# A change to a kernel

A Trainium2 kernel in raw Bass. Each change is traced through the code before it is run; then its result is given, and at the end why.

## The inputs

From the reference program:

~~~python
D_MODEL = 2048
BATCH = 1
SEQ = 256
DEPTH = 1
CHUNK = 64
Q_BLOCK = 128
MIX_WIDTH = D_MODEL
MLA_HEADS = 8
MLA_Q_RANK = 512
MLA_KV_RANK = 256
MLA_NOPE_DIM = 128
MLA_ROPE_DIM = 64
MLA_V_DIM = 128
FOX_HEADS = 8
FOX_HEAD_DIM = 128
D_FF = 5632
MACARON_WEIGHT = 0.5
ROPE_THETA = 10000.0
EPS = 1e-6
N_MOD = 9
FOX_WIDTH = FOX_HEADS * FOX_HEAD_DIM
IN_SIZES = (MLA_Q_RANK, MLA_KV_RANK, MLA_ROPE_DIM, FOX_WIDTH, FOX_WIDTH, FOX_WIDTH, FOX_HEADS)
IN_WIDTH = sum(IN_SIZES)
IN_OFFSETS = tuple(int(v) for v in np.cumsum(IN_SIZES)[:-1])
kernel_name = "hybrid_mla_fox_macaron_adaln_block"
_drawn_inputs = setup_inputs
def setup_inputs(seed: int = 0) -> dict:
    key = jax.random.key(seed)
    ks = jax.random.split(key, 32)
    f32 = jnp.float32
    L, D = DEPTH, D_MODEL
    def w(k, shape, fan_in, mult=1.0):
        return jax.random.normal(k, shape, f32) * (mult * fan_in ** -0.5)
    def gain(k, dim):
        return 1.0 + 0.05 * jax.random.normal(k, (L, dim), f32)
    return {
        "x": jax.random.normal(ks[0], (BATCH, SEQ, D), f32),
        "c": jax.random.normal(ks[1], (BATCH, D), f32),
        "w_ada": w(ks[2], (L, D, N_MOD * D), D, 0.5),
        "b_ada": 0.02 * jax.random.normal(ks[3], (L, N_MOD * D), f32),
        "g_ffn1_pre": gain(ks[4], D),
        "g_ffn1_post": gain(ks[5], D),
        "w1_gate": w(ks[6], (L, D, D_FF), D),
        "w1_up": w(ks[7], (L, D, D_FF), D),
        "w1_down": w(ks[8], (L, D_FF, D), D_FF),
        "g_mix_pre": gain(ks[9], D),
        "g_mix_post": gain(ks[10], D),
        "w_in": w(ks[11], (L, D, IN_WIDTH), D),
        "b_forget": jax.random.uniform(ks[12], (L, FOX_HEADS), f32, 1.0, 4.0),
        "g_q_a": gain(ks[13], MLA_Q_RANK),
        "w_uq": w(ks[14], (L, MLA_Q_RANK, MLA_HEADS * (MLA_NOPE_DIM + MLA_ROPE_DIM)), MLA_Q_RANK),
        "g_kv_a": gain(ks[15], MLA_KV_RANK),
        "w_ukv": w(ks[16], (L, MLA_KV_RANK, MLA_HEADS * (MLA_NOPE_DIM + MLA_V_DIM)), MLA_KV_RANK),
        "w_o": w(ks[17], (L, MIX_WIDTH, D), MIX_WIDTH),
        "g_ffn2_pre": gain(ks[18], D),
        "g_ffn2_post": gain(ks[19], D),
        "w2_gate": w(ks[20], (L, D, D_FF), D),
        "w2_up": w(ks[21], (L, D, D_FF), D),
        "w2_down": w(ks[22], (L, D_FF, D), D_FF),
    }
def setup_inputs(seed=0):
    import zlib
    import numpy as np
    out = dict(_drawn_inputs(seed))
    spreads = {}
    factors = {'g_ffn1_pre': 5.306,
     'g_ffn1_post': 6.992,
     'g_mix_pre': 3.447,
     'g_mix_post': 3.882,
     'g_q_a': 8.0,
     'g_kv_a': 6.447,
     'g_ffn2_pre': 5.647,
     'g_ffn2_post': 8.0}
    for name, (base, spread) in spreads.items():
        noise = np.random.default_rng([zlib.crc32(name.encode()), seed]).standard_normal(out[name].shape)
        drawn = base * np.exp(spread * noise) if base else spread * noise
        out[name] = __import__('jax').numpy.asarray(drawn.astype(out[name].dtype))
    for name, factor in factors.items():
        out[name] = (out[name] * factor).astype(out[name].dtype)
    return out
~~~

## The kernel

This version passes the check below. Parts that the changes do not touch are left out, as marked.

~~~python
from contextlib import ExitStack
import numpy as np
import concourse.bass as bass
from concourse import mybir
F32 = mybir.dt.float32
F32R = mybir.dt.float32r
BF16 = mybir.dt.bfloat16
ALU = mybir.AluOpType
ACT = mybir.ActivationFunctionType
AX_X = mybir.AxisListType.X
P = 128
SEQ = 256
TT = SEQ // P
D = 2048
KD = D // P
FF = 5632
Q_RANK, KV_RANK = 512, 256
NOPE, ROPE, DV = 128, 64, 128
HEADS = 8
CHUNK = 64
EPS = 1e-6
N_MOD = 9
IN_WIDTH = Q_RANK + KV_RANK + ROPE + 3 * HEADS * P + HEADS
NB = 512
FB = FF // NB
DB = D // NB
QK = NOPE + ROPE
MLA_SCALE = float(QK) ** -0.5
FOX_SCALE = float(P) ** -0.5
MASKED = -1e38
C_ID, C_TRI, C_ONE = 0, P, 2 * P
C_COS, C_SIN = 3 * P, 3 * P + TT * ROPE // 2
C_ALL = 3 * P + TT * ROPE
G_PRE = {"ffn1": 144, "mix": 176, "ffn2": 208}
G_POST = {"ffn1": 160, "mix": 192, "ffn2": 224}
G_QA, G_KV = 240, 244
V_ROWS = 246
RING = 8
HI_RING = 4
START_RING = 7
BY_PE = (1, 3, 7, 10, 13)
WIDE = NB // (2 * DB)
OPEN = 8
OPEN_FF = OPEN // 2
GROUPS = [(8, 12, 0), (12, 20, 4), (20, 24, 0), (24, 32, 4), (32, 36, 0)]
WOVEN = "WW" + 8 * "AW" + "AAW" + 36 * "AW" + "AAW"
def pattern(n_w, ada_after):
    seq = []
    for u in range(n_w):
        seq.append(("W", u))
        for _ in range(ada_after.count(u)):
            seq.append(("A", sum(k == "A" for k, _ in seq)))
    return seq
def woven(text):
    return [(kind, text[:n].count(kind)) for n, kind in enumerate(text)]
class Block:
    def __init__(self, at, seq, products):
        self.r, self.w, self.a, self.g = at["r"], at["w"], at["a"], at["g"]
        self.seq = seq
        self.nw = sum(k == "W" for k, _ in seq)
        self.na = len(seq) - self.nw
        at["r"] += len(seq)
        at["w"] += self.nw
        self.w_end = at["w"]
        at["a"] += self.na
        at["g"] += products
    def r_of(self, u):
        return self.r + self.seq.index(("W", u))
    def quarter(self, u):
        return (self.a + u) // 8, (self.a + u) % 8
def make_plan():
    at = dict(r=0, w=0, a=0, g=0)
# ... lines 73 to 86 stand in the diff
    pl["ukv"] = [Block(at, pattern(1, []), 1) for _ in range(4)]
    pl["wo"] = [Block(at, pattern(8, after), 1)
                for after in ([1, 2, 3, 4], [1, 3, 4, 5, 6, 7], [1, 3, 4, 5, 6, 7], [])]
    pl["gu2"] = [Block(at, gu_ada0 if b == 0 else gu_ada if b < 4 else gu, 2) for b in range(FB)]
    pl["down2"] = [Block(at, pattern(22, []), 1) for _ in range(DB)]
    assert at["a"] == 8 * N_MOD * DB
    order = [kind for blocks in sorted(pl.values(), key=lambda v: v[0].r) for b in blocks for kind, _ in b.seq]
    assert len(order) == at["r"]
    tp, owner = {}, []
    def fills(name, n, by):
        tp[name] = len(owner)
        owner.extend((by * n)[:n])
    for f in ("1", "2"):
        fills("mod" + f, 8 if f == "1" else 4, "a" if f == "1" else "va")
        fills("hid" + f, 2 * (FB - 1), "v")
        fills("gate" + f, 4, "a")
        fills("hidlast" + f, 2, "v")
        if f == "1":
            fills("modmix", 4, "va")
            fills("qa", 2, "v")
            fills("kv", 1, "v")
            fills("kpe", 1, "v")
            fills("qr", 2, "v")
            fills("pt", 2 * HEADS, "a")
            fills("gatemix", 4, "a")
    taken = [(o, owner[:n + 1].count(o)) for n, o in enumerate(owner)]
    return pl, tp, taken, order
def build(nc, A, const, out):
    pl, tp, taken, order = make_plan()
    ctx = ExitStack()
    with ctx:
        def sb(name, shape, dt=F32):
            return ctx.enter_context(nc.sbuf_tensor(name, shape, dt))
        def sem(name):
            return ctx.enter_context(nc.semaphore(name))
        mod = sb("mod", [P, N_MOD * KD])
        a_col = sb("a_col", [P, KD])
        g_col = sb("g_col", [P, KD])
        ada_sum = sb("ada_sum", [P, 2 * DB])
        part_sum = sb("part_sum", [P, 12 * 4 * DB])
        c_col = sb("c_col", [P, 2, KD])
        ssq = sb("ssq", [P, TT, DB])
        with nc.sbuf_tensor("raw", [P, RING, 2, NB], F32) as raw:
            pass
        w_lo = sb("w_lo", [P, RING, 2, NB], F32R)
        w_hi = sb("w_hi", [P, HI_RING, 2, NB], F32R)
        x = sb("x", [P, TT, D])
        y = sb("y", [P, TT, D])
        s = sb("s", [P, TT, NB])
        acc = sb("acc", [P, 2, NB])
        tmp = sb("tmp", [P, 2, NB])
        h_hi = sb("h_hi", [P, KD, SEQ], F32R)
        h_lo = sb("h_lo", [P, KD, SEQ], F32R)
        with ExitStack() as mix:
            def mx(name, shape, dt=F32):
                return mix.enter_context(nc.sbuf_tensor(name, shape, dt))
            qa_hi = mx("qa_hi", [P, Q_RANK // P, SEQ], F32R)
            qa_lo = mx("qa_lo", [P, Q_RANK // P, SEQ], F32R)
            ka_hi = mx("ka_hi", [P, KV_RANK // P, SEQ], F32R)
            ka_lo = mx("ka_lo", [P, KV_RANK // P, SEQ], F32R)
            fqk = mx("fqk", [P, 2 * HEADS, SEQ])
            fv = mx("fv", [P, TT, HEADS * P])
            v_mla = mx("v_mla", [P, TT, HEADS * DV])
            qnT = mx("qnT", [P, HEADS, SEQ])
            knT = mx("knT", [P, HEADS, SEQ])
            qrT = mx("qrT", [P, HEADS // 2, SEQ])
            krT = mx("krT", [P, 2, SEQ])
            sel = mx("sel", [P, HEADS, P])
            sel_b = mx("sel_b", [P, HEADS, P], BF16)
            lf = mx("lf", [P, TT, P])
            cumT = mx("cumT", [P, SEQ], BF16)
        chunk = SEQ
        with ExitStack() as start:
            start_acc = start.enter_context(nc.sbuf_tensor("start_acc", [P, 2, 2, NB], F32))
            start.enter_context(nc.sbuf_tensor("start_gap", [P, 8 * chunk], F32))
            part = [start.enter_context(nc.sbuf_tensor("part0", [P, OPEN_FF, TT, NB], F32))]
            start_raw = start.enter_context(nc.sbuf_tensor("start_raw", [P, START_RING, 2, NB], F32))
            part.append(start.enter_context(nc.sbuf_tensor("part1", [P, OPEN_FF, TT, NB], F32)))
        hid_hi = sb("hid_hi", [P, FF // P, SEQ], F32R)
        hid_lo = sb("hid_lo", [P, FF // P, SEQ], F32R)
        cst = sb("cst", [P, C_ALL])
        msk = sb("msk", [P, 3, P], BF16)
        gather = sb("gather", [P, DB, P])
# ... lines 170 to 194 left out
        mps = ctx.enter_context(nc.psum_tensor("mps", [P, 2, NB], F32))
# ... lines 196 to 261 left out
        XN = {"ffn1": 0, "mix": DB, "ffn2": 2 * DB}
# ... lines 263 to 271 left out
        RUNS = {"gu1": ((OPEN_FF, FB - 4 - OPEN_FF), (FB - 4, 1), (FB - 3, 1), (FB - 2, 1), (FB - 1, 1)), "gu2": ((1, 1), (2, 2), (4, 1), (5, FB - 5))}
        def start_weight(w):
            for b in pl["pre"] + pl["gu1"]:
# ... lines 275 to 300 left out
        block = ctx.enter_context(nc.Block())
        @block.sync
        def _(sp):
# ... lines 304 to 349 left out
            for kind, n in woven(WOVEN):
# ... lines 351 to 354 left out
            for b in pl["gu1"][:OPEN_FF]:
                stream(b, lambda u: start_unit(b.w + u))
            for f, gu, down in (("1", "gu1", "down1"), ("2", "gu2", "down2")):
# ... lines 358 to 376 left out
                for b in range(8):
                    at, cols = (0, NB) if b == 0 else (kv0, kvn) if b == 1 else (Q_RANK + kvn + (b - 2) * NB, NB)
                    stream(pl["win"][b], unit_of(w_in, cols, at))
                    if b == 4:
                        sp.wait_ge(w_used, pl["down1"][-1].w_end)
# ... lines 382 to 410 left out
            for n in range(2 + DB):
# ... lines 412 to 414 left out
            sp.wait_ge(out_stored, 16 * (2 + DB))
        @block.scalar
        def _(act):
# ... lines 418 to 437 left out
            def normalise(k, tiles=(1,)):
                act.wait_ge(ref_ready, k + 1)
                for h in range(DB):
# ... lines 441 to 516 left out
            def branch_end(b, k_y, half, k_x=None, following=None):
                warm_root()
                for t in range(TT):
# ... lines 520 to 524 left out
                    nc.scalar.activation(s[:, t, :], pair[b.g % 2][:, t, :], ACT.Square,
                                         accum_out=ssq[:, t, DB - 1:DB]).then_inc(sq_ready, 1)
# ... lines 527 to 567 left out
            for v in range(4 * OPEN):
# ... lines 569 to 577 left out
                elif at % 2 == 0:
# ... lines 579 to 581 left out
                    silu(pl["gu1"][at // 2], t_prev=t0 if at else None, w=2)
# ... lines 583 to 589 left out
            for f, gu, down in (("1", "gu1", "down1"), ("2", "gu2", "down2")):
# ... lines 591 to 726 left out
        def _(dve):
# ... lines 728 to 735 left out
            def ada_unit(b, n, a, i=0, per=0):
# ... lines 737 to 752 left out
                if j0 == 7:
# ... lines 754 to 757 left out
                    at = bass.ds(plus((base + q - first) * 4 * DB, i, 4 * DB if per else 0), 4 * DB)
# ... lines 759 to 770 left out
            def run(b, tasks=None, i=0, per=0, per_w=0, start=0, stop=None, n=NB, before=None):
                a = b.seq.index(("W", start)) if start else 0
                z = b.seq.index(("W", stop)) if stop else len(b.seq)
                for at in range(a, z):
                    kind, u = b.seq[at]
                    if kind == "A":
                        ada_unit(b, at, u, i, per)
                        continue
                    if before is not None:
                        before(u)
                    if tasks and u in tasks:
                        tasks[u]()
                    lo_unit(b, u, i, per, per_w, n)
            def mod_columns(g):
                first, end, _ = GROUPS[g]
                c = slice(DB * first, DB * end)
                dve.wait_ge(sum_ready, g + 1)
                nc.vector.tensor_tensor(mod[:, c], mps[:, 0, 0:DB * (end - first)], col[:, c], ALU.add).then_inc(mod_ready, 1)
# ... lines 789 to 830 left out
            def modulate(name, shift, b):
# ... lines 832 to 848 left out
                def weights(u):
                    run(b, start=u, stop=u + 1)
                for h in range(DB - 1):
# ... lines 852 to 854 left out
                normalise_tile0(DB - 1)
# ... lines 856 to 870 left out
                run(b, start=7)
# ... lines 872 to 901 left out
            def branch_end(b, k, gate, gate_fill, following=None):
                dve.wait_ge(t_taken["a"], taken[gate_fill][1])
                last = slice((DB - 1) * NB, DB * NB)
                for t in range(TT):
                    of_t = slice(t, t + 1)
                    power(k + t, D, DB, of_t)
# ... lines 908 to 923 left out
            def small_tiles():
                dve.wait_ge(small_landed, SMALL)
                nc.vector.tensor_copy(msk[:, 0, :], ident)
                for q in range(DB):
# ... lines 928 to 930 left out
                dve.wait_ge(cols_full, 1)
                nc.vector.tensor_copy(col[:], mps[:, 1, 0:V_ROWS]).then_inc(setup, 1)
                dve.wait_ge(setup, 1)
            for n in range(KD):
                if n in BY_PE:
                    continue
                if n == 5:
                    small_tiles()
                if n == 9:
                    power(N_X0, D, 2)
                if n == 11:
                    refine(N_X0)
                start_ada(n)
            def quarter_columns(e):
                dve.wait_ge(start_sum, e + 1)
                k = slice(DB * e, DB * (e + 1))
                of = lambda v: v[:, 0:2 * KD].rearrange("p (v k) -> p v k", v=2)[:, :, k]
                if e == 0:
                    sums = mps[:, 0, :].rearrange("p (v k n) -> p v k n", v=2, k=DB)[:, :, :, 0]
                else:
                    sums = ada_sum[:, :].rearrange("p (v k) -> p v k", v=2)
                    for v in range(2):
                        nc.vector.tensor_reduce(ada_sum[:, v * DB:(v + 1) * DB],
                                                mps[:, v, :].rearrange("p (c k) -> p c k", c=DB), AX_X, ALU.add)
                    dve.drain()
                nc.vector.tensor_tensor(of(mod), sums, of(col), ALU.add)
                dve.drain()
                nc.vector.scalar_tensor_tensor(a_col[:, k], mod[:, KD:2 * KD][:, k], 1.0,
                                               col[:, G_PRE["ffn1"]:G_PRE["ffn1"] + KD][:, k],
                                               ALU.add, ALU.mult).then_inc(gain_ready, 1)
                dve.drain()
            quarter_columns(0)
            for kind, n in woven(WOVEN):
                if kind == "A":
                    start_ada(KD + n)
                    continue
                turn, place = divmod(n, 2 * OPEN)
                if place == 1 and turn:
                    quarter_columns(turn)
                lo_unit(pre, n)
                if place == 1 and turn:
                    lo_piece("mod1", 2 * turn, h_hi, h_lo)
                    lo_piece("mod1", 2 * turn + 1, h_hi, h_lo)
                if turn == 0 and place < 2:
                    lo_piece("mod1", place, h_hi, h_lo)
            quarter_columns(3)
            run(pl["gu1"][0], stop=1)
            lo_piece("mod1", 6, h_hi, h_lo)
            lo_piece("mod1", 7, h_hi, h_lo)
            for n, b in enumerate(pl["gu1"][:OPEN_FF]):
                run(b, {3: lambda: hidden(pl["gu1"][n - 1])} if n else None, start=0 if n else 1)
                if n:
                    lo_hid(tp["hid1"] + 2 * (n - 1), TH["hid1"] + 2 * (n - 1), 4 * (n - 1))
            for f, gu, down in (("1", "gu1", "down1"), ("2", "gu2", "down2")):
                first, th = pl[gu][0], TH["hid" + f]
                pre_v = 0 if f == "1" else 6
                if f == "2":
                    power(N_XM, D, 2)
                    refine(N_XM)
                    modulate("mod2", shift, first)
                for start, count in RUNS[gu]:
                    before, b, at = pl[gu][start - 1], pl[gu][start], 2 * (start - 1)
                    with dve.Fori(0, count) as i:
                        def last_block():
                            hidden(before, i, 16, 1)
                        def last_hidden():
                            lo_hid(tp["hid" + f] + at, th + at, (i + (start - 1)) * 4, i, 2)
                        run(b, {4: last_block, 7: last_hidden}, i, len(b.seq), 16)
                b0, last = pl[down][0], pl[gu][-1]
                dve.drain()
                mod_columns(0 if f == "1" else 4)
                dve.drain()
                gate_columns(pre_v + 2, G_POST["ffn" + f], 0.5)
                lo_unit(b0, 0)
                lo_unit(b0, 1)
                hidden(last)
                lo_hid(tp["hidlast" + f], th + 2 * (FB - 1), 4 * (FB - 1))
                k_y = N_Y1 if f == "1" else N_Y2
                fills = [tp["gate" + f] + j for j in range(DB)]
                for n, b in enumerate(pl[down]):
                    def last_down(n=n):
                        if n:
                            evac_y(pl[down][n - 1], k_y, n - 1, gate_ffn, fills[n - 1])
                            if f == "1" and n in (1, 3):
                                mod_columns(n // 2 + 1)
                    run(b, {4: last_down}, start=2 if n == 0 else 0)
                if f == "2":
                    branch_end(pl[down][-1], k_y, gate_ffn, fills[-1])
                    break
                dve.drain()
                shift = gain_columns(3, G_PRE["mix"])
                branch_end(pl[down][-1], k_y, gate_ffn, fills[-1], pl["win"][0])
                win = pl["win"]
                power(N_X1, D, 2)
                refine(N_X1)
                modulate("modmix", shift, win[0])
                def take_qa():
                    b = win[0]
                    refine(N_QA)
                    for t in range(TT):
                        ins = nc.vector.tensor_scalar(y[:, t, 0:Q_RANK], pair[b.g % 2][:, t, :], rstd[:, t:t + 1],
                                                      None, ALU.mult)
                    ins.then_inc(evac[b.g % 2], 1)
                def take_kv():
                    b = win[1]
                    bank = pair[b.g % 2]
                    dve.wait_ge(forget_landed, 16)
                    nc.vector.tensor_copy(kpe[:, 0, :, 0:ROPE], bank[:, :, KV_RANK:KV_RANK + ROPE])
                    nc.vector.tensor_tensor(fz[:, 1], bank[:, :, KV_RANK + ROPE:KV_RANK + ROPE + HEADS],
                                            fz[:, 0, 0:1, :].to_broadcast([P, TT, HEADS]), ALU.add)
                    refine(N_KV)
                    for t in range(TT):
                        ins = nc.vector.tensor_scalar(y[:, t, Q_RANK:Q_RANK + KV_RANK], bank[:, t, 0:KV_RANK],
                                                      rstd[:, t:t + 1], None, ALU.mult)
                    ins.then_inc(evac[b.g % 2], 1)
                    dve.drain()
                    nc.vector.scalar_tensor_tensor(fz[:, 2], fz[:, 1], -1.0, fz[:, 1], ALU.mult,
                                                   ALU.max).then_inc(fz_v, 1)
                def rotate(x1, x2, o1, o2, cos, sin, shape):
                    dve.drain()
                    size = shape[1] * shape[2]
                    part = [tmp[:, k // 2, (k % 2) * size:(k % 2 + 1) * size].rearrange("p (a b) -> p a b", a=shape[1])
                            for k in range(4)]
                    for k, (u, v) in enumerate(((x1, cos), (x2, sin), (x1, sin), (x2, cos))):
                        nc.vector.tensor_tensor(part[k], u, v, ALU.mult)
                    dve.drain()
                    nc.vector.tensor_tensor(o1, part[0], part[1], ALU.subtract)
                    return nc.vector.tensor_tensor(o2, part[2], part[3], ALU.add)
                half = ROPE // 2
                cos = cst[:, C_COS:C_COS + TT * half].rearrange("p (t e) -> p t e", t=TT)
                sin = cst[:, C_SIN:C_SIN + TT * half].rearrange("p (t e) -> p t e", t=TT)
                def copy_fill(n, dst, rows=P, width=2):
                    dve.wait_ge(t_full, n + 1)
                    src = tps[0:rows, n % 2, 0:width * SEQ]
                    if width > 1:
                        src = src.rearrange("p (c t) -> p c t", c=width)
                    nc.vector.tensor_copy(dst, src).then_inc(t_taken["v"], 1)
                def before_unit(n, u):
                    if u == 2 and n == 4:
                        dve.wait_ge(t_full, tp["kpe"] + 1)
                        for k, rows in enumerate((slice(0, ROPE), slice(ROPE, P))):
                            ins = nc.vector.tensor_copy(krT[rows, k, :], tps[rows, tp["kpe"] % 2, 0:SEQ])
                        ins.then_inc(t_taken["v"], 1)
                    gain_qa, gain_kv = col[:, G_QA:G_QA + 4], col[:, G_KV:G_KV + 2]
                    if (n, u) == (1, 5):
                        power(N_QA, Q_RANK, 1)
                    if (n, u) == (1, 7):
                        take_qa()
                    if (n, u) == (2, 2):
                        scale_piece(tp["qa"], 0, gain_qa, None)
                    if (n, u) == (2, 4):
                        lo_piece("qa", 0, qa_hi, qa_lo)
                        scale_piece(tp["qa"], 1, gain_qa, None)
                    if (n, u) == (2, 5):
                        power(N_KV, KV_RANK, 1)
                    if (n, u) == (2, 6):
                        lo_piece("qa", 1, qa_hi, qa_lo)
                    if (n, u) == (2, 7):
                        take_kv()
                    if (n, u) == (3, 2):
                        scale_piece(tp["kv"], 0, gain_kv, None)
                    if (n, u) == (3, 4):
                        lo_piece("kv", 0, ka_hi, ka_lo)
                    if (n, u) == (3, 5):
                        rotate(kpe[:, 0, :, 0:half], kpe[:, 0, :, half:ROPE], kpe[:, 1, :, 0:half], kpe[:, 1, :, half:ROPE],
                               cos, sin, [P, TT, half])
                        dve.drain()
                        nc.vector.tensor_copy(kpe[:, 1, :, ROPE:], kpe[:, 1, :, 0:ROPE]).then_inc(rot_ready, 1)
                    if (n, u) == (3, 6):
# ... lines 1100 to 1126 left out
                for n in range(1, 8):
                    run(win[n], n=KV_RANK + ROPE if n == 1 else NB, before=lambda u: before_unit(n, u))
# ... lines 1129 to 1148 left out
                for n in range(N_ATT + 6):
# ... lines 1150 to 1176 left out
                    if 0 <= n - N_ATT < 4:
                        run(wo[0], start=n - N_ATT, stop=n - N_ATT + 1)
                run(wo[0], start=4, stop=5)
                for n, b in enumerate(wo):
                    tasks = {}
                    if n:
                        if n == 3:
                            tasks[3] = lambda: mod_columns(3)
                        tasks[4] = lambda n=n: evac_y(wo[n - 1], N_YM, n - 1, gate_mix, tp["gatemix"] + n - 1)
                    run(b, tasks, start=5 if n == 0 else 0)
                dve.drain()
                shift = gain_columns(6, G_PRE["ffn2"])
                branch_end(wo[-1], N_YM, gate_mix, tp["gatemix"] + DB - 1, pl["gu2"][0])
        @block.tensor
        def _(pe):
# ... lines 1192 to 1291 left out
            def start_tile(tile, j, first, last):
                column = ones[:, 0:1] if j is None else c_col[:, 1, j:j + 1]
                for k in range(2 * DB):
# ... lines 1295 to 1299 left out
            def start_columns(e):
# ... lines 1301 to 1305 left out
                for k in range(2 * DB):
# ... lines 1307 to 1315 left out
            def sum_columns(g):
                first, end, base = GROUPS[g]
                pe.wait_ge(part_ready, end - GROUPS[0][0])
                if g:
                    pe.wait_ge(mod_ready, g)
                rows = part_sum[:, 4 * DB * base:4 * DB * (base + end - first)].rearrange("p (k q) -> p k q", q=DB)
                for q in range(DB):
                    ins = nc.tensor.matmul(mps[:, 0, 0:DB * (end - first)], gather[:, q, :], rows[:, :, q],
                                           start=q == 0, stop=q == DB - 1)
                ins.then_inc(sum_ready, 1)
            def gate_rows(name, t0):
                pe.wait_ge(gate_ready, GATE[name] + 1)
                for j in range(DB):
                    transposes(t0 + j, [g_col[:, k:k + 1].to_broadcast([P, P]) for k in range(4 * j, 4 * j + 4)])
            def gate_up(b, i=0, per=0, per_w=0, per_g=0, ready=None, after=None, ahead=None):
                for u in range(16):
                    if ahead is not None:
                        ahead(u)
                    g = b.g + u // 8
                    if u % 8 == 0:
                        bank_free(g, i, per_g)
                    if ready is not None and u == 0:
                        first_unit(b, "mod2")
                        continue
                    if ready is not None and u < 8:
                        pe.wait_ge(h_ready, ready + u + 1)
                    unit(b, u, h_hi, h_lo, 2 * (u % 8), g, u % 8 == 0, u % 8 == 7, i, per, per_w)
                    if after is not None and u == 2:
                        after()
            pe.wait_ge(c_ready, 1)
            start_turn(1)
            start_turn(3)
            pe.wait_ge(small_landed, SMALL)
            nc.tensor.transpose(mps[:, 1, 0:P], y[:, 0, 0:P], ident)
            rest = V_ROWS - P
            nc.tensor.transpose(mps[:, 1, P:V_ROWS], y[0:rest, 0, P:2 * P], cst[0:rest, 0:rest]).then_inc(cols_full, 1)
            pe.wait_ge(setup, 1)
            start_turn(7)
            start_turn(10)
            turn_x(tp["mod1"], XN["ffn1"], 0)
            turn_x(tp["mod1"], XN["ffn1"], 1)
            start_turn(13)
            keep_warm(6)
            start_columns(0)
            keep_warm(16)
            for v in range(4 * OPEN):
                turn, at = v // OPEN, v % OPEN
                if turn == 0:
                    bank_free(v)
                else:
                    pe.wait_ge(restored, v - OPEN + 1)
                for half in range(2):
                    b, u = start_weight(2 * v + half)
                    if at == 0:
                        pe.wait_ge(h_ready, HR["ffn1"] + 2 * turn + half + 1)
                    unit(b, u, h_hi, h_lo, 4 * turn + 2 * half, v, turn == 0 and half == 0, half == 1, added=turn > 0)
                if turn < 3 and at == 1:
                    for cp in (2 * turn + 2, 2 * turn + 3):
                        turn_x(tp["mod1"], XN["ffn1"], cp)
                if turn < 3 and at == OPEN - 2:
                    start_columns(turn + 1)
                if turn == 3 and at % 2 == 0 and at:
                    pe.wait_ge(evac[1], v // 2)
                    turn_s(tp["hid1"] + at - 2)
            for f, gu, down in (("1", "gu1", "down1"), ("2", "gu2", "down2")):
                first, t0 = pl[gu][0], tp["hid" + f]
                by_v = sum(who == "v" for who, _ in taken[:t0])
                if f == "2":
                    pe.wait_ge(mod_ready, 4)
                    keep_warm(66)
                    gate_up(first, ready=HR["ffn2"], ahead=lambda u: turn_ahead("mod2", XN["ffn2"], u, 4))
                pe.wait_ge(t_taken["a"], taken[t0 - 1][1])
                for start, count in RUNS[gu]:
                    before, b, at = pl[gu][start - 1], pl[gu][start], 2 * (start - 1)
                    with pe.Fori(0, count) as i:
                        def turn_last():
                            pe.wait_ge(evac[(before.g + 1) % 2], (before.g + 1) // 2 + 1 + i)
                            pe.wait_ge(t_taken["v"], by_v + at + i * 2)
                            turn_s(t0 + at, False)
                        gate_up(b, i, len(b.seq), 16, 1, after=turn_last)
                    if start == (FB - 4 if f == "1" else 4):
                        sum_columns(0 if f == "1" else 4)
                last = pl[gu][-1]
                gate_rows("ffn" + f, tp["gate" + f])
                pe.wait_ge(evac[(last.g + 1) % 2], (last.g + 1) // 2 + 1)
                turn_s(tp["hidlast" + f])
                who, count = taken[tp["hidlast" + f] + 1]
                for n, b in enumerate(pl[down]):
                    bank_free(b.g)
                    for u in range(18 if n == DB - 1 else 22):
                        if n == 0 and u == 20:
                            pe.wait_ge(t_taken[who], count)
                        unit(b, u, hid_hi, hid_lo, 2 * u, b.g, u == 0, u == 21)
                    if f == "1" and n in (0, 2):
                        sum_columns(n // 2 + 1)
                    if n == DB - 1:
                        skewed_units(b, hid_hi, hid_lo, lambda u: 2 * u)
                if f == "2":
                    break
                win = pl["win"]
                pe.wait_ge(mod_ready, 3)
                keep_warm(66)
                for n, b in enumerate(win):
                    bank_free(b.g)
                    for u in range(8):
                        if n == 0:
                            turn_ahead("modmix", XN["mix"], u, 3)
                            if u == 0:
                                first_unit(b, "modmix")
                                continue
                            pe.wait_ge(h_ready, HR["mix"] + u + 1)
                        if 2 <= n <= 5:
                            turned_unit(b, u, h_hi, h_lo, 2 * u, b.g, u == 0, u == 7)
                        else:
                            unit(b, u, h_hi, h_lo, 2 * u, b.g, u == 0, u == 7,
                                 n=KV_RANK + ROPE + HEADS if n == 1 else NB)
                        if n and u == (7 if n <= 3 else 5):
                            prev = win[n - 1]
                            if n <= 2:
                                pe.wait_ge(evac[prev.g % 2], prev.g // 2 + 1)
                            if n == 1:
                                for k in range(2):
                                    transposes(tp["qa"] + k, [y[:, t, c * P:(c + 1) * P]
                                                              for c in (2 * k, 2 * k + 1) for t in range(TT)])
                            if n == 2:
                                transposes(tp["kv"], [y[:, t, Q_RANK + c * P:Q_RANK + (c + 1) * P]
                                                      for c in range(2) for t in range(TT)])
                            if n == 3:
                                pe.wait_ge(rot_ready, 1)
                                transposes(tp["kpe"], [kpe[:, 1, t, :] for t in range(TT)])
                            if n == 5:
                                pe.wait_ge(fz_v, 3)
                                nc.tensor.matmul(mps[:, 1, 0:P], lf[:, 0, :], tri, start=True, stop=True)
                                nc.tensor.matmul(mps[:, 1, P:SEQ], lf[:, 0, :], ones, start=True, stop=False)
                                nc.tensor.matmul(mps[:, 1, P:SEQ], lf[:, 1, :], tri, start=False,
                                                 stop=True).then_inc(cum_full, 1)
                uq, ukv, wo = pl["uq"], pl["ukv"], pl["wo"]
                pe.wait_ge(h_ready, HR["kv"] + 1)
                bank_free(uq[0].g)
                for u in range(2):
                    unit(uq[0], u, qa_hi, qa_lo, 2 * u, uq[0].g, u == 0, u == 1)
                for b in uq[1:]:
                    bank_free(b.g)
                    for u in range(2):
                        turned_unit(b, u, qa_hi, qa_lo, 2 * u, b.g, u == 0, u == 1)
                for b in ukv[:2]:
                    bank_free(b.g)
                    turned_unit(b, 0, ka_hi, ka_lo, 0, b.g, True, True)
                for b in ukv[2:]:
                    bank_free(b.g)
                    unit(b, 0, ka_hi, ka_lo, 0, b.g, True, True)
                pe.wait_ge(rot_ready, 1 + TT)
                for k in range(2):
                    transposes(tp["qr"] + k, [q_rope[:, t, c * P:(c + 1) * P] for c in (2 * k, 2 * k + 1) for t in range(TT)])
                pe.wait_ge(evac[ukv[2].g % 2], ukv[2].g // 2 + 1)
                pe.wait_ge(sel_ready, 1)
                pe.wait_ge(cum_ready, 1)
                def scores(n):
                    bank = score_bank(n)
                    if n >= 4:
                        pe.wait_ge(exp_ready, n - 3)
                    tiles = []
                    for t in range(TT):
                        q, keys = slice(t * P, (t + 1) * P), slice(0, (t + 1) * P)
                        tiles.append((t == 0, q, keys, bank[:, P * t:P * t + (t + 1) * P],
                                      bank[:, P * t + t * P:P * t + (t + 1) * P]))
                    if n < HEADS:
                        for first, q, keys, o, _ in tiles:
                            nc.tensor.matmul(o, fqk[:, n, q], fqk[:, HEADS + n, keys], start=first, stop=False, skip_group_check=True)
                        for _, _, _, _, diagonal in tiles:
                            nc.tensor.matmul(diagonal, msk[:, 0, :], msk[:, 1, :], start=False, stop=False, skip_group_check=True)
                        for _, _, keys, o, _ in tiles:
                            ins = nc.tensor.matmul(o, sel_b[:, n, :], cumT[:, keys], start=False, stop=True, skip_group_check=True)
                    else:
                        h = n - HEADS
                        for first, q, keys, o, _ in tiles:
                            nc.tensor.matmul(o, qnT[:, h, q], knT[:, h, keys], start=first, stop=False, skip_group_check=True)
                            nc.tensor.matmul(o, qrT[:, h // 2, q], krT[:, h % 2, keys], start=False, stop=False, skip_group_check=True)
# ... lines 1494 to 1535 left out
                for n, b in enumerate(wo):
                    if n:
                        bank_free(b.g)
                    for u in range(0 if n else 4, 8 if n < DB - 1 else 4):
# ... lines 1540 to 1542 left out
                    if n == DB - 1:
                        skewed_units(b, h_hi, h_lo, rows_of_wo)
                    if n == 2:
                        sum_columns(3)
# ... lines 1547 to 1560 left out
    for at, f in ((C_COS, np.cos), (C_SIN, np.sin)):
# ... lines 1562 to 1593 left out
~~~

## The check

Each version is built for the chip and then run in the instruction-level simulator with its race detector on. The run must end, and the outputs must be finite and agree with the reference within bounds. A version can fail by a data race, a semaphore race, a deadlock, NaN or inf, wrong values, a read of memory that it has not written, or a refusal by the build. The simulator fills memory that was never written with NaN and refuses most reads of bytes that still belong to an earlier tile. The race detector takes semaphore waits and drains, with what follows from them, as order. Queue order serves between TensorE's matmuls and transposes, except in the row-tile case below; on another engine it does not order a compute instruction's write after an earlier compute instruction's read, whatever the distance. It also counts as data races, when nothing orders them, two engines on one PSUM bank and 32-partition quadrant, reads included; two matmuls from different row tiles of one tiling mode into one bank and quadrant; and two Pool instructions in which different Q7 cores both read or both write the same 16 partitions, the cores being counted from each operand's start partition. A wait on an engine's compute instruction covers its earlier compute instructions. Most reads of SBUF or PSUM bytes last written under another tensor's name are refused, padding included.

## Change 1, to the kernel above

~~~diff
--- before.py
+++ after.py
@@ -73,14 +73,14 @@
     pl = {}
     pl["pre"] = [Block(at, woven(WOVEN.count("W") * "W"), 3 * OPEN)]
     at["a"] += 2 * KD * DB // 2
-    gu_ada = pattern(16, [4, 5, 7, 8, 10, 11, 13, 14])
+    gu_ada = pattern(16, list(range(0, 16, 2)))
     gu = pattern(16, [])
     gu_ada0 = pattern(16, list(range(8, 16)))
-    pl["gu1"] = [Block(at, woven(text), 2) for text in ("WWAWAW", "WWAWAW", "WWAWWA", "WWAWAW")]
+    pl["gu1"] = [Block(at, woven(text), 2) for text in ("WWAWAW", "WWAWAW", "WWAWAW", "WAWWAW")]
     pl["gu1"] += [Block(at, gu_ada, 2) for b in range(OPEN_FF, FB - 4)]
-    gu_more = [4, 5, 6, 7, 8, 9, 10, 11, 12, 13, 14, 15]
+    gu_more = [u for u in range(16) if u % 4 != 3]
     pl["gu1"] += [Block(at, pattern(16, gu_more), 2) for b in range(4)]
-    pl["down1"] = [Block(at, pattern(22, list(range(4, 20 if n < DB - 1 else 12))), 1) for n in range(DB)]
+    pl["down1"] = [Block(at, pattern(22, [u for u in range(21) if u % 4 != 3] if n < DB - 1 else list(range(0, 16, 2))), 1) for n in range(DB)]
     win_ada = [[6, 7], [3, 5, 7], [1, 3, 5, 6, 7]] + 5 * [[1, 3, 4, 5, 6, 7]]
     pl["win"] = [Block(at, pattern(8, after), 1) for after in win_ada]
     pl["uq"] = [Block(at, pattern(2, []), 1) for _ in range(3)]
~~~

### Trace

1. Hunk, line by line.
- `gu_ada` changes from `[4,5,7,8,10,11,13,14]` to `0,2,...,14`. It is used by gu1[4..6] and gu2[1..3].
- The first four gu1 texts: the third changes from `WWAWWA` to `WWAWAW`, the fourth from `WWAWAW` to `WAWWAW`.
- `gu_more` changes from 4..15 to every u with u % 4 != 3, for gu1[7..10].
- `down1` changes from A after 4..19 (4..11 in the last block) to u in 0..20 with u % 4 != 3 (0,2,..,14 in the last).
- Touched: order of W and A units in the weight ring, the `r` index, and the `part_sum` quarters with `part_ready`. No new buffer, bank or operand.

2. Are the totals kept? `gu_ada` has 8 before and 8 after. Each of the four texts has 4 W and 2 A. `gu_more` has 12 and 12. `down1`: 21 values less {3,7,11,15,19} leaves 16, and the last has 8. So `at["a"]`, every `b.a`, every `b.r` at block start and `len(b.seq)` stay the same; `assert at["a"] == 8 * N_MOD * DB` and the Fori strides hold.

3. Quarter timing. The a index starts at 64, quarter 8. gu1[0..3] give 8 units (quarter 8), gu1[4..6] give quarters 9..11, so 4 are complete before `sum_columns(0)`, which needs 12-8=4 and comes after gu1[7]. gu1[7..10] give 48 units, quarters 12..17. down1[0] starts at a=144, quarter 18, and carries 18 and 19. `sum_columns(1)` needs 12 after down1[0], and DVE's matching `mod_columns(1)` stands at W4 of down1[1], after that block's units. In `down1[1..2]` quarters 20..23 reach 16 for `sum_columns(2)`. The plan's counts fit.

4. Slots of `part_sum`. Quarter 20 goes to base 0, its first A unit after W0 of down1[1]; group 0 was read before `mod_columns(0)` waited on `sum_ready`. Quarter 24 goes to base 4, its first A unit now after W0 of down1[3]; group 1 was closed by `mod_columns(1)` in down1[1]. The earlier positions overwrite nothing still to be read.

5. Does DVE execute every A in the new positions? In `run`, a starts at `b.seq.index(("W", start))` when start is nonzero. gu1[0]: `run(..., stop=1)` covers index 0 up to W1, then `start=1` covers the rest, so its As are all met. gu1[3] has `start=0`, so the A after W0 is met. The Fori blocks run from 0. gu2[0] keeps `gu_ada0`, and win is unchanged.

6. down1[0] is different. DVE issues `lo_unit(b0, 0)` and `lo_unit(b0, 1)` directly, then `run(b, {4: last_down}, start=2 if n == 0 else 0)`. The new sequence begins W0 A0 W1 A1 W2 A2 W3 W4 A3. `index(("W",2))` is 4, so `run` covers positions 4 onward. A0 (position 1) and A1 (position 3) reach no printed `ada_unit` call. Formerly the sequence began W0 W1 W2 W3 W4 A0, index 2, and nothing was lost.

7. What follows? `order` and `len(b.seq)` still count both As, so the ring holds two stripes, a=144 and 145 (quarter 18, j0=0 and 1), that DVE neither sums nor releases. At best the modulation columns of quarter 18 miss two of eight contributions and start from an old accumulator. The body of `ada_unit` and SP's slot waits are left out, so the exact release count is unseen.

8. If slot reuse waits on a cumulative count of consumed A units, that count stays 2 short from here. RING is 8. While As are dense, two later As inside the window can cover the lack. In down1[3] the last A follows W14; then W15..W21 and win[0] W0..W6 are 14 W units before the next A. Reusing the slots of the last As would need a count that DVE can produce only after units not yet loaded. SP waits for DVE and DVE for a load: a cycle. A release attached to a count of all units would run short likewise.

9. Races? A lacking release makes SP wait longer, not shorter, so early overwrite does not follow. PE consumes W units only in the printed `unit` calls, and those are unchanged.

10. Weighing: the two skipped A units of down1[0] are certain on every schedule. A hang on ring slots is the likely first symptom, with wrong modulation values if the hidden releases tolerate the gap. Forecast: deadlock, wrong values second.

Verdict before the run: it deadlocks (chance of passing: 3 in 100).

### Result

The version deadlocked.

~~~text
DeadlockException: Deadlock detected!
simulate(): machine quiescent with 41 timeline(s) still parked — deadlock:
  core 0 I-1008: parked on SemWait { wait: SyncWait { sync_type: semaphore, id: 116, ant_name: Some("w_used"), wait_mode: sem_ge_imm, wait_value: Some(261), wait_reg: None }, receive_overhead_ns: 0 }
  core 0 I-11170: parked on SemWait { wait: SyncWait { sync_type: semaphore, id: 115, ant_name: Some("raw_used"), wait_mode: sem_ge_imm, wait_value: Some(399), wait_reg: None }, receive_overhead_ns: 29 }
~~~

## Trying a fix

Step 6 found this fault: the two As of `down1[0]` before W2 reach no `ada_unit`. `down1[3]` ends at `r` = 400, so a count of DVE's finished units stops at 398, likely the one short of `raw_used` 399 for W20. The `w_used` wait for 261, unit 18 of that block (242 + 19), likely only follows. DVE must run both As.

~~~diff
--- before.py
+++ after.py
@@ -1002,6 +1002,5 @@
                 dve.drain()
                 gate_columns(pre_v + 2, G_POST["ffn" + f], 0.5)
-                lo_unit(b0, 0)
-                lo_unit(b0, 1)
+                run(b0, stop=2)
                 hidden(last)
                 lo_hid(tp["hidlast" + f], th + 2 * (FB - 1), 4 * (FB - 1))
~~~

`run(b0, stop=2)` covers W0 A0 W1 A1, and the later call with `start=2` begins at exactly W2, so all 38 units are consumed once. In `down2` it issues the same two W units as before. The new risk is `hidden(last)` directly after an A unit, but the passing kernel already had this in `gu1[1]` before W3. Hidden waits of the left-out bodies on the new order remain the main doubt. Chance of passing: 85 in 100.

The patched version passed the check.

The pass confirms that executing both skipped A units lets the run end with values within bounds; the patched version was not run on a chip. The patch cures the fault, and neither order string nor pattern of the change is given up. It does not show which left-out lines issue the two waits: tying 399 to W20, and calling the other wait a follower, rest on a guess at them, marked likely.

## Why change 1 failed

The rule comes from the code: a unit that `at["r"] += len(seq)` counts must also be executed, and `run` starts at `b.seq.index(("W", start))`, so whatever stands before that index is left to the calls in front of it. The old pattern `range(4, ...)` put no A unit there and so protected the two hand-issued W units. A chip would be expected to hang too: the debugging page of the Trainium skill names unsatisfiable waits as a cause of hangs (not run).

The trace in hindsight. Step 6 decided it, and the counts in steps 2 to 6 recompute correctly. One statement in step 9 is false: PE also consumes W units in `first_unit`, `turned_unit` and `skewed_units`, and the last four units of `down1[3]` go through `skewed_units`. Those calls are unchanged too, so the forecast does not suffer. Step 8 rested on left-out lines and offered two readings; the message supports its last sentence, "A release attached to a count of all units would run short likewise", and not the count of A units alone. Its talk of the last As' slots was a guess: the last A of `down1[3]` has r = 392, and the printed waits do not show that slot as the blocker. The result settles hang against wrong values. The second effect, incomplete quarter 18 sums, would enter at `sum_columns(1)` and `mod_columns(1)`, but the run hung before any output could be compared. The patched version executes both units, so it has neither.

To carry over. When units are moved earlier in an interleaved schedule, check each consumer that issues the first units by hand and resumes by index: every entry before the resume point must still be executed. Keeping the totals equal does not show this.
